# A change to a kernel

A Trainium2 kernel in Tile for eight cores. Each change is traced through the code before it is run; then its result is given, and at the end why.

## The inputs

From the reference program:

~~~python
D_MODEL = 1024
BATCH = 1
SEQ = 128
DEPTH = 1
DEC_BATCH = 1
DEC_SEQ = 2048
PAST_LEN = 128
GRID_W = 64
D_MIX = D_MODEL
A_W = D_MIX // 4
B_W = D_MIX // 4
B_GROUPS = 4
B_HD = B_W // B_GROUPS
CHUNK = 128
C_W = D_MIX // 2
C_HEADS = 8
C_HD = C_W // C_HEADS
WIN_ROWS = 8
WIN_COLS = 16
Q_BLOCK = WIN_COLS
K_BLOCK = 2 * WIN_COLS
N_COL_BLOCKS = GRID_W // Q_BLOCK
CONV_K = 3
ALPHA = (2 * DEPTH) ** 0.25
BETA = (8 * DEPTH) ** -0.25
ATTN_SCALE = C_HD ** -0.5
NEG_INF = -1e30
_BRANCH_WIDTHS = (A_W, A_W, A_W, A_W, B_W, B_W, B_W, C_W, C_W, C_W, C_W)
IN_W = sum(_BRANCH_WIDTHS)
SPLIT_POINTS = tuple(sum(_BRANCH_WIDTHS[:i + 1]) for i in range(len(_BRANCH_WIDTHS) - 1))
kernel_name = "hybrid_dit_conv_gmlp_natten_step"
_first_inputs = setup_float32
_narrow_inputs = setup_float32
~~~

The reference program's inputs, by name, type and shape, before any split over the cores:

~~~text
x_prompt: bfloat16 [1, 128, 1024]
x_sample: bfloat16 [1, 2048, 1024]
cache_k: bfloat16 [1, 1, 128, 8, 64]
cache_v: bfloat16 [1, 1, 128, 8, 64]
c: bfloat16 [1, 1024]
c_ctx: bfloat16 [1024]
w_ada: bfloat16 [1, 1024, 3072]
b_ada: bfloat16 [1, 3072]
w_in: bfloat16 [1, 1024, 3840]
conv_w: bfloat16 [1, 3, 256]
gmlp_ln_g: bfloat16 [1, 256]
gmlp_ln_b: bfloat16 [1, 256]
w_spatial: bfloat16 [1, 4, 128, 128]
b_spatial: bfloat16 [1, 4, 128]
rpb: bfloat16 [1, 8, 15, 31]
w_out: bfloat16 [1, 1024, 1024]
ln_g: bfloat16 [1, 1024]
ln_b: bfloat16 [1, 1024]
~~~

## The kernel

This version passes the check below. Parts that the changes do not touch are left out, as marked.

~~~python
from contextlib import ExitStack
import numpy as np
import ml_dtypes
import concourse.bass as bass
from concourse import mybir
from concourse.libnrt import PhysicalAddress
from concourse.replica_groups import get_dma_mask_from_physical, logical_to_physical_core_id
BF = mybir.dt.bfloat16
F32 = mybir.dt.float32
ALU = mybir.AluOpType
ACT = mybir.ActivationFunctionType
NEG = -1e30
ALPHA = 2 ** 0.25
SHARD = ("core_a", "core_b", "hbm")
def input_shard_spec():
    return {"w_ada": (None, None, SHARD), "b_ada": (None, SHARD)}
def _tables():
    offs = [0, -8, -8, -16]
    g = np.zeros((62, 4, 2, 47), np.float32)
    for h2 in range(2):
        for t in range(31):
            for j in range(4):
# ... lines 23 to 47 left out
def kernel(tc, ins, outs):
    nc = tc.nc
    P = 128
# ... lines 51 to 68 left out
    with sb as sb, wk as wk, pmm as pmm, ps_s as ps_s, ps_t as ps_t, ps_v as ps_v:
        def T(shape, dt=BF, name=None, pool=sb, **kw):
            return pool.tile(shape, dt, name=name, **kw)
        def mmps():
            return pmm.tile([P, 512], F32, name="mm")
        mhalf = T([P, 1], F32, name="mhalf")
        nc.vector.memset(mhalf[:], -0.5)
        QB = T([P, 4, 4, 4, 2, 16], name="QB")
        QP = T([P, 4, 2, 16], name="QP")
        BM = T([P, 4, 4, 512], name="BM")
# ... lines 79 to 92 left out
        nc.scalar.activation(dum[:], mhalf[:], ACT.Tanh)
        pid = nc.partition_id([mybir.EngineType.SP])
        xs = ins["x_sample"]
        xp = ins["x_prompt"]
# ... lines 97 to 111 left out
        def gsrc(kg):
            return bass.AP(tensor=gba.tensor, offset=gba.offset + kg * 8, ap=[list(gba.ap[0]), [1, 8], [47, 8], [1, 16]])
        bada = T([1, 384], name="bada")
        nc.gpsimd.dma_start(out=bada[:], in_=ins["b_ada"][:, :])
        blob = T([P, 128], name="blob")
        nc.gpsimd.dma_start(out=blob[:, 0:128], in_=c_blob[:, :])
        ident = blob[:, 0:128]
        nc.gpsimd.dma_start(out=gt[62:63].rearrange("p a b -> p (a b)"), in_=c_cmr[:, :])
        rp = T([60, 2, 31], name="rp")
        for hp in range(4):
            nc.gpsimd.dma_start(out=rp[hp * 15:(hp + 1) * 15, :, :],
                                in_=ins["rpb"][0, 2 * hp:2 * hp + 2].rearrange("h d t -> d h t"))
        win = ins["w_in"][0].rearrange("(k p) c -> p k c", p=P)
        W = {}
        wdma = {}
        def load_w(nm, c0, n, slot):
            W[nm] = T([P, 8, n], name=slot)
            wdma[nm] = nc.sync.dma_start(out=W[nm][:], in_=win[:, :, c0:c0 + n])
        W["k"] = T([P, 8, 512], name="w0")
        nc.sync.dma_start(out=W["k"][:, 0:4, :], in_=win[:, 0:4, 2304:2816])
        rowc = T([P, 50], name="rowc")
        nc.sync.dma_start(out=rowc[:], in_=c_row[bass.ds(pid, 1), :].rearrange("o f -> (o f)").partition_broadcast(P))
        rm = rowc[:, 0:48].rearrange("p (a b) -> p a b", a=4)
        ck = T([P, 512], name="ck")
        wsp = T([P, 4, P], name="wsp")
        wso = T([64, P], name="wso")
        def loads1():
            load_w("q", 1792, 512, "w2")
            load_w("v", 1280, 256, "wv")
            nc.sync.dma_start(out=ck[:], in_=ins["cache_k"][0, 0].rearrange("l h d -> l (h d)"))
            nc.sync.dma_start(out=wsp[:], in_=ins["w_spatial"][0].rearrange("g p q -> p g q"))
            for g in range(4):
                nc.sync.dma_start(out=wso[g * 16:(g + 1) * 16, :], in_=ins["w_spatial"][0, g, bass.ds(pid * 16, 16), :])
# ... lines 145 to 156 left out
        lnbp = T([P, 256], name="lnbp")
        wo, wo_dma = [None, None], {}
        def load_wo(h, slot):
            wo[h] = T([P, 8, 512], name=slot)
            wo_dma[h] = nc.sync.dma_start(out=wo[h][:], in_=ins["w_out"][0].rearrange("(k p) c -> p k c", p=P)[:, :, h * 512:(h + 1) * 512])
        def loads2():
            load_w("gc", 3328, 512, "w3")
            nc.sync.dma_start(out=cv[:], in_=ins["cache_v"][0, 0].rearrange("l h d -> l (h d)"))
            nc.sync.dma_start(out=lngb[:], in_=ins["gmlp_ln_g"][0, :].partition_broadcast(P))
            nc.sync.dma_start(out=lnbb[:], in_=ins["gmlp_ln_b"][0, :].partition_broadcast(P))
            load_w("gb", 1536, 256, "wgb")
        def loads3():
            load_w("u", 1024, 256, "wu")
            for c2 in range(2):
                nc.sync.dma_start(out=cw[:, c2, :], in_=ins["conv_w"][0, :, c2 * 128:(c2 + 1) * 128].rearrange("k c -> c k"),
                                  allow_slow_non_contiguous=True)
            nc.sync.dma_start(out=bsb[:], in_=ins["b_spatial"][:, :, :])
            nc.sync.dma_start(out=bso[:], in_=ins["b_spatial"][:, :, bass.ds(pid * 16, 16)])
            nc.sync.dma_start(out=pair[:], in_=c_pair[:, :].rearrange("p (a b) -> p a b", a=2))
        def loads4():
            for h in range(2):
                nc.sync.dma_start(out=xr[h * 64:(h + 1) * 64, :], in_=xs[0, bass.ds(pid * 256, 64), h * 512:(h + 1) * 512])
            nc.gpsimd.memset(xpr[:], 0.0)
            for q4 in range(4):
                nc.sync.dma_start(out=xpr[q4 * 32:q4 * 32 + 16, :], in_=xp[0, bass.ds(pid * 16, 16), q4 * 256:(q4 + 1) * 256])
            for dst, src in ((lng2, "ln_g"), (lnb2, "ln_b")):
                for h in range(2):
                    nc.sync.dma_start(out=dst[h * 64:(h + 1) * 64, :], in_=ins[src][0, h * 512:(h + 1) * 512].partition_broadcast(64))
            for dst, src in ((lngp, "ln_g"), (lnbp, "ln_b")):
                for h in range(4):
                    nc.sync.dma_start(out=dst[h * 32:(h + 1) * 32, :], in_=ins[src][0, h * 256:(h + 1) * 256].partition_broadcast(32))
        Z = T([P, 7200 + 3584], name="Z")
        land = [Z[:, o:o + 3584].rearrange("p (r c) -> p r c", r=7) for o in (7200, 0, 3584)]
        land = [None] + land
        every = T([P, 8, 6], F32, name="every")
        ev = every[:].rearrange("p r (b t) -> p (r b) t", t=2)
        evp = T([P, 1280], name="evp")
        KW = T([P, 3, 4, 256], name="KW")
        VB = T([P, 3, 4, 512], name="VB")
        recv = nc.dram_tensor("recv_buf", [8, P, 512], BF)
        gd = nc.dram_tensor("gate_buf", [2, 1024], BF)
        recvp = nc.dram_tensor("recvp_buf", [8, P, 256], BF)
        eps = 1e-5
        magic = float(0x5F3759DF + 1)
        I32 = mybir.dt.int32
        def rsqrt_dve(x, name):
            y = T([P, 1], F32, name="y_" + name, pool=wk)
            t = T([P, 1], F32, name="t_" + name, pool=wk)
            yi = y[:].bitcast(I32)
            nc.vector.tensor_scalar(out=yi, in0=x.bitcast(I32), scalar1=1, scalar2=-1, op0=ALU.logical_shift_right, op1=ALU.bitwise_xor)
            nc.vector.tensor_scalar(out=yi, in0=yi, scalar1=magic, scalar2=0.0, op0=ALU.add, op1=ALU.add)
            for _ in range(2):
                nc.vector.scalar_tensor_tensor(out=t[:], in0=y[:], scalar=x, in1=y[:], op0=ALU.mult, op1=ALU.mult)
                nc.vector.tensor_scalar(out=t[:], in0=t[:], scalar1=-0.5, scalar2=1.5, op0=ALU.mult, op1=ALU.add)
                nc.vector.tensor_tensor(out=y[:], in0=y[:], in1=t[:], op=ALU.mult)
            return y
        last_pow = [None]
        def rstd_of(mv, n, name):
            r = T([P, 1], F32, name="rstd_" + name, pool=wk)
            nc.vector.tensor_scalar(out=mv[:n, 1:2], in0=mv[:n, 1:2], scalar1=eps, scalar2=0.0, op0=ALU.add, op1=ALU.add)
            last_pow[0] = nc.gpsimd.tensor_tensor(out=r[:n], in0=mv[:n, 1:2], in1=mhalf[:n], op=ALU.pow).ins
            return r
        def stats(src, n, width, name):
            k = max(1, width // 512)
            st = T([P, k, 6], F32, name="st_" + name, pool=wk)
            for i in range(k):
                w = width // k
                nc.vector.bn_stats(out=st[:n, i, :], in_=src[:n, i * w:(i + 1) * w])
            mv = T([P, 2], F32, name="mv_" + name, pool=wk)
            nc.vector.bn_aggr(out=mv[:n], in_=st[:n].rearrange("p a b -> p (a b)"))
            return mv
        with tc.collective(replica_groups=[list(range(8))], sems=11,
                           shared_outs=[every[:].rearrange("p a b -> p (a b)"), evp[:], KW[:].rearrange("p a b c -> p (a b c)"),
                                        VB[:].rearrange("p a b c -> p (a b c)"),
                                        recv[:, :, :], recvp[:, :, :], Z[:]]) as cc:
            s_mod, s_p, s_k, s_v = cc.sems[:4]
            s_out = cc.sems[4:11]
            def arms(fn, eng=(mybir.EngineType.Pool,)):
                for arm in tc.SwitchCoreId(list(eng), n=128):
                    rank = arm.logical % 8
                    def send(dst, src, sem, r):
                        ph = logical_to_physical_core_id(arm.logical - rank + r, arm.node_id_4)
                        pa = PhysicalAddress.from_phys(ph, node_id=arm.node_id_4)
                        mask = get_dma_mask_from_physical(arm.pa.phys, ph)
                        cc.remote_dma(dst, src, remote_sem=sem, pid=pa.pnc, routing_id=pa.rid, dma_engine_mask=mask)
                    def incs(r):
                        ph = logical_to_physical_core_id(arm.logical - rank + r, arm.node_id_4)
                        return bin(get_dma_mask_from_physical(ph, arm.pa.phys)).count("1")
                    fn(rank, send, incs)
            man = tc.manual_schedule(engines={mybir.EngineType.DVE, mybir.EngineType.Pool, mybir.EngineType.PE})
            man.__enter__()
            rT = T([63, 60], name="rT")
            nc.vector.memset(rT[:], 1.0)
# ... lines 250 to 254 left out
            for b in range(3):
                nc.tensor.matmul(pm[b][:, 0:2], lhsT=bada[:, b * 128:(b + 1) * 128], rhs=one2[:, 0:2], start=True, stop=False)
            for kt in range(8):
                for b in range(3):
# ... lines 259 to 263 left out
            xns, mvs, rs_ = {}, {}, {}
            def xstat(idx, xt, n, mid=None, tail=True):
                st = T([P, 2, 6], F32, name="st_x", pool=wk, bufs=3)
                nc.vector.bn_stats(out=st[:n, 0, :], in_=xt[:n, 0:512])
                if mid:
                    mid()
                nc.vector.bn_stats(out=st[:n, 1, :], in_=xt[:n, 512:1024])
                if not tail:
                    return st
                xaggr(idx, st, n)
            def xaggr(idx, st, n):
                mv = T([P, 2], F32, name="mv_x", pool=wk, bufs=3)
                nc.vector.bn_aggr(out=mv[:n], in_=st[:n].rearrange("p a b -> p (a b)"))
                nc.vector.tensor_scalar(out=mv[:n, 1:2], in0=mv[:n, 1:2], scalar1=eps, scalar2=0.0, op0=ALU.add, op1=ALU.add)
                mvs[idx] = mv
            def xpow(idx, n):
                r = T([P, 1], F32, name="rx", pool=wk, bufs=3)
                nc.gpsimd.tensor_tensor(out=r[:n], in0=mvs[idx][:n, 1:2], in1=mhalf[:n], op=ALU.pow)
                rs_[idx] = r
            def xnorm(idx, xt, n, step=8):
                xn = T([P, 1024], name="xn", pool=wk, bufs=3)
                nc.vector.tensor_scalar(out=xn[:n], in0=xt[:n], scalar1=mvs[idx][:n, 0:1], scalar2=rs_[idx][:n], op0=ALU.subtract, op1=ALU.mult)
                out = []
                for a in range(0, 8, step):
                    pt = ps_t.tile([P, 1024], BF, name="pt")
                    for kt in range(a, a + step):
                        nc.tensor.transpose(pt[:, (kt - a) * n:(kt - a + 1) * n], xn[:n, kt * 128:(kt + 1) * 128], ident[:n, :n])
                    out.append(pt[:, :step * n].rearrange("p (k t) -> p k t", k=step))
                return out
            def modops():
                for b in range(3):
                    mi = nc.vector.tensor_copy(mod[:, 2 * b:2 * b + 2], pm[b][:, 0:2])
                k2 = nc.sync.dma_start(out=W["k"][:, 4:8, :], in_=win[:, 4:8, 2304:2816])
                load_w("vv", 2816, 512, "w1")
                for d in (k2, wdma["vv"]):
                    tc.add_manual_dep(d.ins, mi.ins.name, mybir.DependencyInfo(mybir.DependencyClass.Sync, mybir.DependencyReason.DATA), reason="pace")
                with tc.issue_after(wdma["vv"].ins):
                    loads1()
            xstat(0, x0, P)
# ... lines 303 to 309 left out
            warm = ps_v.tile([P, 512], F32, name="pv")
            def keep_warm(n):
                for _ in range(n):
                    nc.tensor.matmul(warm[:], lhsT=x0[:, 0:128], rhs=x0[:, 0:512], start=True, stop=True)
            keep_warm(2)
            nc.scalar.activation(xT[:, :, 1:129], v, ACT.Copy)
# ... lines 316 to 331 left out
            v2, = xnorm(2, x2, 20)
            cc.wait_inc(s_mod, inc, acquire=[every[:].rearrange("p a b -> p (a b)")])
            man.__exit__(None, None, None)
            nc.vector.tensor_scalar(out=ev[:, 8:16, :], in0=ev[:, 8:16, :], scalar1=1.0, scalar2=0.0, op0=ALU.add, op1=ALU.add)
            modc = ev
            hT = T([P, 8, 276], name="hT")
            def hmain(kt):
                if kt not in (2, 5):
                    nc.vector.tensor_scalar(out=hT[:, kt, 1:257], in0=xT[:, kt, 1:257], scalar1=modc[:, 8 + kt, 1:2], scalar2=modc[:, kt, 1:2], op0=ALU.mult, op1=ALU.add)
                else:
                    nc.scalar.activation(hT[:, kt, 1:257], xT[:, kt, 1:257], ACT.Identity, scale=modc[:, 8 + kt, 1:2], bias=modc[:, kt, 1:2])
# ... lines 343 to 355 left out
            def chmaj(w, c0, lo, n):
                p = mmps()
                for kt in range(8):
                    mm = nc.tensor.matmul(p[:, :n], lhsT=w[:, kt, c0:c0 + 128], rhs=hT[:, kt, lo:lo + n], start=(kt == 0), stop=(kt == 7))
                last_mm[0] = mm.ins
                return p
            TB = Z[:, 4256:6176].rearrange("p (r k) -> p r k", k=32)
            def bias_pre():
                with tc.issue_after(last_mm[0]):
                    ptr = ps_v.tile([P, 1024], BF, name="pv")
                    nc.tensor.transpose(ptr[:62, :60], rp[:].rearrange("p a b -> p (a b)"), ident[:60, :60])
                    nc.scalar.activation(rT[0:62, :], ptr[:62, :60], ACT.Copy)
            def bias_tables():
                scope = tc.issue_after(last_mm[0])
                scope.__enter__()
                for kg in range(4):
                    pb = ps_s.tile([P, 512], F32, name="S") if kg % 2 else mmps()
# ... lines 373 to 381 left out
            def kevac(hp, p):
                nc.scalar.activation(KW[:, 1, hp, :].rearrange("p (c r) -> p r c", r=4), p[:, 0:256].rearrange("p (r c) -> p r c", r=4), ACT.Copy)
# ... lines 384 to 391 left out
            for hp in (2, 3):
                kevac(hp, chmaj(W["k"], hp * 128, 1, 256))
            man = tc.manual_schedule(engines={mybir.EngineType.DVE})
            man.__enter__()
            nc.vector.tensor_tensor(out=hh[:, :, 0:2], in0=v2[:, :, 0:2], in1=modc[:, 8:16, 1:2].to_broadcast([P, 8, 2]), op=ALU.mult)
# ... lines 397 to 400 left out
            nc.vector.tensor_scalar(out=ghl[:].rearrange("p t k -> p k t"), in0=ev[:, 16:24, :], scalar1=1.0 / ALPHA, scalar2=0.0, op0=ALU.mult, op1=ALU.add)
            man.__exit__(None, None, None)
            bias_tables()
            k_last = last_mm[0]
            def send_k(rank, send, incs):
                src = KW[:, 1].rearrange("p a b -> p (a b)")
                send(KW[:, 0].rearrange("p a b -> p (a b)"), src, s_k, (rank + 1) % 8)
                send(KW[:, 2].rearrange("p a b -> p (a b)"), src, s_k, (rank + 7) % 8)
            arms(send_k)
            with tc.issue_after(wdma["q"].ins):
                loads2()
            for half in range(2):
# ... lines 413 to 416 left out
            for jj, half, k0, c0, n in ((1, 0, 0, 8, 24), (1, 1, 24, 0, 8), (2, 0, 0, 24, 8), (2, 1, 8, 0, 24)):
                with tc.issue_after(wdma["gb"].ins):
                    nc.sync.dma_start(out=VB[k0 * 4:(k0 + n) * 4, 1, jj, :], in_=VB[c0 * 4:(c0 + n) * 4, 1, 3 * half, :])
            def bm_op(eng, i, hp):
                return eng.tensor_tensor(
                    out=BM[:, i, hp, 0:384].rearrange("p (s c r) -> p s r c", s=3, r=4),
                    in0=TB[:, hp * 15 + 3 - i:hp * 15 + 15 - i, :].rearrange("p (s r) c -> p s r c", s=3),
                    in1=rm[:, i, :].rearrange("p (s r) -> p s r", s=3).unsqueeze(3).to_broadcast([P, 3, 4, 32]), op=ALU.add)
            with tc.issue_after(hv.ins):
                for i in range(2):
                    for hp in range(4):
                        bmi = bm_op(nc.vector, i, hp)
            for hp in range(4):
                bm3 = bm_op(nc.gpsimd, 3, hp)
            def send_v(rank, send, incs):
                src = VB[:, 1].rearrange("p a b -> p (a b)")
                send(VB[:, 0].rearrange("p a b -> p (a b)"), src, s_v, (rank + 1) % 8)
                send(VB[:, 2].rearrange("p a b -> p (a b)"), src, s_v, (rank + 7) % 8)
            arms(send_v)
            for hp in range(4):
# ... lines 437 to 441 left out
                for h2 in range(2):
# ... lines 443 to 445 left out
                    qpi = nc.vector.tensor_scalar(out=QP[sl, hp, h2, :], in0=p[sl, 258:274], scalar1=0.125, scalar2=0.0, op0=ALU.mult, op1=ALU.add)
                with tc.issue_after(qpi.ins):
                    bm2 = bm_op(nc.vector, 2, hp)
            with tc.issue_after(wdma["gb"].ins):
                loads3()
            tc.add_manual_dep(wdma["u"].ins, q1.ins.name, mybir.DependencyInfo(mybir.DependencyClass.Sync, mybir.DependencyReason.DATA), reason="pace")
            ckT = T([P, 4, P], name="ckT")
            scope = tc.issue_after(k_last)
            scope.__enter__()
            ptc = ps_t.tile([P, 1024], BF, name="pt")
# ... lines 456 to 458 left out
                nc.tensor.transpose(ptc[:, 512 + g * 128:640 + g * 128], wsp[:, g, :], ident[:])
            nc.scalar.activation(ckT[:], ptc[:, :512].rearrange("p (a b) -> p a b", a=4), ACT.Copy)
            wsT = T([P, 4, P], name="wsT")
            nc.scalar.activation(wsT[:], ptc[:, 512:].rearrange("p (a b) -> p a b", a=4), ACT.Copy)
            pto = ps_t.tile([P, 1024], BF, name="pt")
            nc.tensor.transpose(pto[:, :64], wso[:], ident[:64, :64])
            wsoT = T([P, 64], name="wsoT")
            nc.vector.tensor_copy(wsoT[:], pto[:, :64])
            nc.tensor.transpose(pto[:16, 128:256], ghl[:].rearrange("p t k -> p (t k)"), ident[:])
            gT = T([16, P], name="gT")
            nc.vector.tensor_copy(gT[:], pto[:16, 128:256])
            scope.__exit__(None, None, None)
            gate = T([P, 1024], name="gate")
            gatep = T([P, 256], name="gatep")
            gw = nc.sync.dma_start(out=gd[:, :].rearrange("t (k p) -> (t k) p", p=P), in_=gT[:])
            order = ExitStack()
            order.enter_context(tc.issue_after(gw.ins))
            load_w("a2", 512, 512, "w2")
            order.enter_context(tc.issue_after(wdma["a2"].ins))
            load_w("a1", 0, 512, "w1")
            order.enter_context(tc.issue_after(wdma["a1"].ins))
            gr = [nc.sync.dma_start(out=gate[:], in_=gd[1, :].partition_broadcast(P))]
            for q4 in range(4):
                gr.append(nc.sync.dma_start(out=gatep[q4 * 32:q4 * 32 + 32, :], in_=gd[0, q4 * 256:q4 * 256 + 256].partition_broadcast(32)))
            for d in gr:
                tc.add_manual_dep(d.ins, gw.ins.name, mybir.DependencyInfo(mybir.DependencyClass.Sync, mybir.DependencyReason.DATA), reason="gate rows")
            order.enter_context(tc.issue_after(gr[-1].ins))
            load_wo(0, "w0")
            order.close()
            man = tc.manual_schedule(engines={mybir.EngineType.PE, mybir.EngineType.Pool})
            man.__enter__()
            p = mmps()
            cuts = [[], [], [], []]
            for w, n, base in ((W["k"], 512, 0), (W["vv"], 512, 512), (W["v"], 256, 1024)):
                for g in range(4):
                    a, b = max(base, g * 320), min(base + n, g * 320 + 320)
                    if a < b:
                        cuts[g].append((w, a - base, a - g * 320, b - a))
            seq = []
            for g in range(4):
                at = 0
                for w, c0, o, n in cuts[g]:
                    for kt in range(8):
                        seq.append((at, g, kt, w, c0, o, n))
                        at += n
            for _, g, kt, w, c0, o, n in sorted(seq, key=lambda e: e[:3]):
                nc.tensor.matmul(p[g * 32:g * 32 + 32, o:o + n], lhsT=hT[:, kt, 244:276], rhs=w[:, kt, c0:c0 + n], start=(kt == 0), stop=(kt == 7), tile_position=(0, 32 * g))
            kvs = T([P, 320], name="kvs")
            kvc = nc.vector.tensor_copy(kvs[:], p[:, :320])
            def wait_k(rank, send, incs):
                n = incs((rank + 1) % 8) + incs((rank + 7) % 8)
                cc.wait_inc(s_k, n, acquire=[KW[:].rearrange("p a b c -> p (a b c)")])
            def wait_v(rank, send, incs):
                n = incs((rank + 1) % 8) + incs((rank + 7) % 8)
                cc.wait_inc(s_v, n, acquire=[VB[:].rearrange("p a b c -> p (a b c)")])
            arms(wait_k)
            inc = 0
            for g in range(4):
                inc += cc.remote_dma_broadcast_einops(evp[:, g * 320:g * 320 + 320], kvs[g * 32 + 15:g * 32 + 31, :], remote_sem=s_p, repeat="R p f -> S (R p) f")
            for b in (bm2, bm3):
                tc.add_manual_dep(kvc.ins, b.ins.name, mybir.DependencyInfo(mybir.DependencyClass.Sync, mybir.DependencyReason.DATA), reason="landing buffer free")
            yT = T([P, 8, 384], name="wada")
            with tc.issue_after(bmi.ins):
                nc.vector.tensor_copy(edge[:], rowc[:, 48:50])
                nc.vector.memset(yT[:, :, 274:290], 0.0)
            arms(wait_v)
            cc.wait_inc(s_p, inc, acquire=[evp[:], Z[:, 0:7200]])
            tgc = T([P, 4, 274], name="tgc")
            tgb = T([P, 2, 274], name="tgb")
            def silu2(out, p, n):
                th = T([P, 276], F32, name="th", pool=wk)
                nc.scalar.activation(th[:, :n], p[:, :n], ACT.Tanh, scale=0.5)
                nc.vector.scalar_tensor_tensor(out=out, in0=th[:, :n], scalar=1.0, in1=p[:, :n], op0=ALU.add, op1=ALU.mult)
            vln = T([P, 3, 256], name="vln")
            def gln(src, idx):
                mv = stats(src, P, 256, "g")
                nc.vector.tensor_scalar(out=mv[:, 1:2], in0=mv[:, 1:2], scalar1=eps, scalar2=0.0, op0=ALU.add, op1=ALU.add)
                r = rsqrt_dve(mv[:, 1:2], "g")
                n_ = T([P, 256], name="gn", pool=wk)
                nc.vector.tensor_scalar(out=n_[:], in0=src, scalar1=mv[:, 0:1], scalar2=r[:], op0=ALU.subtract, op1=ALU.mult)
                nc.vector.tensor_tensor(out=n_[:], in0=n_[:], in1=lngb[:], op=ALU.mult)
                nc.vector.tensor_tensor(out=vln[:, idx, :], in0=n_[:], in1=lnbb[:], op=ALU.add)
            with tc.issue_after(wo_dma[0].ins):
                load_wo(1, "w3")
            with tc.issue_after(wo_dma[1].ins):
                loads4()
            def gv(t):
                p = mmps()
                for kt in range(8):
                    nc.tensor.matmul(p[:, :256], lhsT=hT[:, kt, 1 + t * 128:129 + t * 128], rhs=W["v"][:, kt, :], start=(kt == 0), stop=(kt == 7))
                nc.scalar.activation(gvs[:, t, :], p[:, :256], ACT.Copy)
# ... lines 550 to 552 left out
            units, pvs = {}, {}
            last_ss = [None]
            dve_first = [None]
            last_pt = [None]
            def sm_front(u, S, bias, nk):
                nm = T([P, 1], F32, name="nm", pool=wk, bufs=4)
                sm = u["sm"] = T([P, 1], F32, name="sm", pool=wk, bufs=4)
                Pt = u["Pt"] = T([P, 512], name="Pt", pool=wk, bufs=3)
                if bias is not None:
                    ss = T([P, 512], F32, name="ss", pool=wk, bufs=3)
                    with ExitStack() as stk:
                        if dve_first[0] is not None:
                            stk.enter_context(tc.issue_after(dve_first[0]))
                        last_ss[0] = nc.vector.tensor_tensor_reduce(out=ss[:], in0=S[:, :512], in1=bias, scale=-1.0, scalar=3e38, op0=ALU.add, op1=ALU.min, accum_out=nm[:]).ins
                    nc.scalar.activation(Pt[:], ss[:], ACT.Exp, bias=nm[:], scale=-1.0, accum_out=sm[:])
                else:
                    nc.vector.tensor_reduce(out=nm[:], in_=S[:, :nk], axis=mybir.AxisListType.X, op=ALU.max, negate=True)
                    nc.scalar.activation(Pt[:, :nk], S[:, :nk], ACT.Exp, bias=nm[:], accum_out=sm[:])
                rs = T([P, 1], F32, name="rs", pool=wk, bufs=4)
                nc.vector.reciprocal(rs[:], sm[:])
                dg = u["dg"] = T([P, P], name="dg", pool=wk, bufs=4)
                nc.vector.tensor_scalar(out=dg[:], in0=ident, scalar1=rs[:], scalar2=0.5, op0=ALU.mult, op1=ALU.mult)
            def sm_tr(u, nk):
                pt = ps_t.tile([P, 512], F32, name="pt")
                for g in range(nk // 128):
                    nc.tensor.matmul(pt[:, g * 128:(g + 1) * 128], lhsT=u["Pt"][:, g * 128:(g + 1) * 128], rhs=u["dg"][:], start=True, stop=True)
                PT = u["PT"] = T([P, 512], name="PT", pool=wk, bufs=3)
                last_pt[0] = nc.scalar.activation(PT[:, :nk], pt[:, :nk], ACT.Copy).ins
            def att_S(k):
                i, hp = divmod(k, 4)
                u = units[k] = {}
                S = ps_s.tile([P, 512], F32, name="S")
                for j in range(4):
                    nc.tensor.matmul(S[j * 32:(j + 1) * 32, 0:384], lhsT=QB[:, hp, i, j].rearrange("p a b -> p (a b)"),
                                     rhs=KW[:, :, hp, blk[j] * 4:blk[j] * 4 + 128], start=True, stop=True, tile_position=(0, 32 * j))
                for j in range(4):
                    nc.tensor.matmul(S[j * 32:(j + 1) * 32, 384:512], lhsT=QB[:, hp, i, j].rearrange("p a b -> p (a b)"),
                                     rhs=ckT[:, hp, :], start=True, stop=True, tile_position=(0, 32 * j))
                sm_front(u, S, BM[:, i, hp, :], 512)
            def att_T(k):
                sm_tr(units[k], 512)
            def att_PV(k):
                i, hp = divmod(k, 4)
                PT = units[k]["PT"]
                if hp == 0:
                    pvs[i] = ps_v.tile([P, 4, P], F32, name="pv")
# ... lines 599 to 611 left out
            def chm(w, c0, lo, n, post):
                d = {}
                def half(a):
                    if a == 0:
                        d["p"] = mmps()
                    for kt in range(a * 4, a * 4 + 4):
                        nc.tensor.matmul(d["p"][:, :n], lhsT=W[w][:, kt, c0:c0 + 128], rhs=hT[:, kt, lo:lo + n], start=(kt == 0), stop=(kt == 7))
                    if a:
                        post(d["p"])
                return [(0.57, lambda: half(0)), (0.57, lambda: half(1))]
            def gb_post(c2):
                return lambda p: silu2(tgb[:, c2, :], p, 274)
            def u_post(c2):
                return lambda p: nc.vector.scalar_tensor_tensor(out=ug[:, c2, :], in0=p[:, :274], scalar=0.5, in1=tgb[:, c2, :], op0=ALU.mult, op1=ALU.mult)
            def a_chunks(c2):
                d = {}
                def p0(p):
                    d["ca"] = T([P, 276], name="ca", pool=wk)
                    nc.scalar.activation(d["ca"][:], p[:, :276], ACT.Copy)
                def p1(p):
                    z = T([P, 276], name="z", pool=wk)
                    nc.vector.tensor_tensor(out=z[:], in0=p[:, :276], in1=d["ca"][:], op=ALU.mult)
                    nc.vector.tensor_scalar(out=z[:, 0:259:258], in0=z[:, 0:259:258], scalar1=edge[:, 0:1], scalar2=0.0, op0=ALU.mult, op1=ALU.add)
                    nc.vector.tensor_scalar(out=z[:, 257:276:18], in0=z[:, 257:276:18], scalar1=edge[:, 1:2], scalar2=0.0, op0=ALU.mult, op1=ALU.add)
                    cv1 = d["cv1"] = T([P, 274], F32, name="cv1", pool=wk)
                    nc.scalar.activation(cv1[:], z[:, 0:274], ACT.Copy, scale=cw2[:, c2, 0:1])
                    nc.vector.scalar_tensor_tensor(out=cv1[:], in0=z[:, 1:275], scalar=cw2[:, c2, 1:2], in1=cv1[:], op0=ALU.mult, op1=ALU.add)
                    nc.vector.scalar_tensor_tensor(out=cv1[:], in0=z[:, 2:276], scalar=cw2[:, c2, 2:3], in1=cv1[:], op0=ALU.mult, op1=ALU.add)
                def p2(p):
                    d["tga"] = T([P, 274], name="tga", pool=wk)
                    silu2(d["tga"][:], p, 274)
                    nc.vector.tensor_tensor(out=d["tga"][:], in0=d["tga"][:], in1=d["cv1"][:], op=ALU.mult)
                def p3(p):
                    nc.vector.tensor_tensor(out=yT[:, c2, 0:274], in0=p[:, :274], in1=d["tga"][:], op=ALU.mult)
                return (chm("a2", c2 * 128, 0, 276, p0) + chm("a1", c2 * 128, 0, 276, p1)
                        + chm("a2", 256 + c2 * 128, 1, 274, p2) + chm("a1", 256 + c2 * 128, 1, 274, p3))
            def gmlp_mix(t, n, brow, rhs):
                p = mmps()
                for g2 in range(2):
                    for c2 in range(2):
                        o = p[g2 * 64:(g2 + 1) * 64, c2 * n:(c2 + 1) * n]
                        nc.tensor.matmul(o, lhsT=one2[:, 0:64], rhs=brow[:, 2 * c2 + g2, :], start=True, stop=False, tile_position=(0, 64 * g2))
                        nc.tensor.matmul(o, lhsT=vln[:, t, c2 * 128 + g2 * 64:c2 * 128 + g2 * 64 + 64], rhs=rhs(2 * c2 + g2), start=False, stop=True, tile_position=(0, 64 * g2))
                lo = (0, 128, 258)[t]
                nc.vector.tensor_tensor(out=yT[:, 2:4, lo:lo + n], in0=p[:, 0:2 * n].rearrange("p (c q) -> p c q", c=2), in1=ug[:, :, lo:lo + n], op=ALU.mult)
            def gm(t):
                if t < 2:
                    return (0.4, lambda: gmlp_mix(t, 128, bsb, lambda g: wsT[:, g, :]))
                return (0.2, lambda: gmlp_mix(2, 16, bso, lambda g: wsoT[:, g * 16:(g + 1) * 16]))
            pu = {}
            def prompt_k():
                kpT = pu["kpT"] = T([P, 4, P], name="kpT")
                ptk = ps_t.tile([P, 1024], BF, name="pt")
                for hp in range(4):
                    nc.tensor.transpose(ptk[:, hp * 128:(hp + 1) * 128], evp[:, hp * 128:(hp + 1) * 128], ident[:])
                nc.vector.tensor_copy(kpT[:], ptk[:, :512].rearrange("p (a b) -> p a b", a=4))
            def prompt_s():
                S = ps_s.tile([P, 512], F32, name="S")
                for hp in range(4):
                    nc.tensor.matmul(S[hp * 32:(hp + 1) * 32, 0:128], lhsT=QP[:, hp].rearrange("p a b -> p (a b)"), rhs=pu["kpT"][:, hp, :], start=True, stop=True, tile_position=(0, 32 * hp))
                sm_front(pu, S, None, 128)
            def prompt_pv():
                p = mmps()
                for hp in range(4):
                    nc.tensor.matmul(p[:, hp * 32:(hp + 1) * 32], lhsT=evp[:, 512 + hp * 128:640 + hp * 128], rhs=pu["PT"][:, hp * 32:(hp + 1) * 32], start=True, stop=True)
                for h2 in range(2):
                    sl = slice(h2 * 64, h2 * 64 + 64)
                    nc.vector.tensor_tensor(out=yT[sl, 4:8, 258:274], in0=p[sl, 0:128].rearrange("p (h a q) -> p h a q", h=4, a=2)[:, :, h2, :],
                                            in1=tgc[sl, :, 258:274], op=ALU.mult)
# ... lines 681 to 685 left out
            def ln_a(d, src, n):
                d["src"], d["n"] = src, n
                st = T([P, 6], F32, name="sto", pool=wk, bufs=3)
                nc.vector.bn_stats(out=st[:], in_=src)
                mv = d["mv"] = T([P, 2], F32, name="mvo", pool=wk, bufs=3)
                nc.vector.bn_aggr(out=mv[:], in_=st[:])
                last_mv[0] = nc.vector.scalar_tensor_tensor(out=mv[:, 1:2], in0=mv[:, 0:1], scalar=mv[:, 0:1], in1=mv[:, 1:2], op0=ALU.mult, op1=ALU.add).ins
            def ln_f(d, g_, b_, dst, cols, after_first=None):
                r, src, on = d["ms"][:, 3:4], d["src"], d["on"]
                with ExitStack() as stk:
                    for c in cols:
                        cs = slice(c, c + 256)
                        nc.vector.scalar_tensor_tensor(out=on[:, cs], in0=src[:, cs], scalar=d["ms"][:, 0:1], in1=g_[:, cs], op0=ALU.subtract, op1=ALU.mult)
                        if c == 0:
                            nc.vector.reciprocal(r, r)
                        lo = nc.vector.scalar_tensor_tensor(out=dst[:, cs], in0=on[:, cs], scalar=r, in1=b_[:, cs], op0=ALU.mult, op1=ALU.add)
                        stk.enter_context(tc.issue_after(lo.ins))
            def ln_b(d, k, g_, mode, b_=None, dst=None, cols=(0, 256)):
                src, n = d["src"], d["n"]
                pst = mmps()
# ... lines 706 to 725 left out
            def ln_c(d, g_, b_, dst):
                on, ms, src, n = d["on"], d["ms"], d["src"], d["n"]
                if d["mode"] == "act":
                    with tc.issue_after(last_pt[0]):
                        nc.scalar.activation(on[:, :n], src, ACT.Identity, scale=ms[:, 3:4], bias=ms[:, 4:5])
                    e = nc.vector if n == 512 else nc.gpsimd
                    e.tensor_tensor(out=on[:, :n], in0=on[:, :n], in1=g_[:, :n], op=ALU.mult)
                    last_yo[0] = e.tensor_tensor(out=dst, in0=on[:, :n], in1=b_[:, :n], op=ALU.add).ins
                else:
                    nc.vector.scalar_tensor_tensor(out=dst, in0=on[:, :n], scalar=ms[:, 3:4], in1=b_[:, :n], op0=ALU.mult, op1=ALU.add)
            wf = []
            yo = [T([P, 512], name="yo%d" % i) for i in range(4)]
            yp = T([P, 256], name="yp")
            rd = [{} for _ in range(5)]
            def row_chunks(i):
                xt = (x0, x1)[i // 2]
                c0 = (i % 2) * 64
                def part(kts, first):
# ... lines 744 to 746 left out
                    if first and i >= 1:
                        for h in range(2):
                            nc.tensor.matmul(p[h * 64:h * 64 + 64, :512], lhsT=ident[:, c0:c0 + 64], rhs=xt[:, h * 512:h * 512 + 512], start=True, stop=False, tile_position=(0, 64 * h))
                    for kt in kts:
                        for h in range(2):
                            nc.tensor.matmul(p[h * 64:h * 64 + 64, :512], lhsT=yT[:, kt, i * 64:i * 64 + 64], rhs=wf[h][:, kt, :], start=(kt == 0 and i == 0), stop=(kt == 7), tile_position=(0, 64 * h))
                    if 7 in kts:
                        if i < 2:
                            ys = T([P, 512], F32, name="xn", pool=wk, bufs=3)
                            if i == 0:
                                nc.vector.tensor_tensor(out=ys[:], in0=p[:, :512], in1=xr[:], op=ALU.add)
                                ln_a(rd[i], ys[:], 512)
                            else:
                                ln_a(rd[i], p[:, :512], 512)
                                nc.scalar.activation(ys[:], p[:, :512], ACT.Copy)
                                rd[i]["src"] = ys[:]
                            dve_first[0] = last_mv[0]
                        else:
                            ln_a(rd[i], p[:, :512], 512)
                return [(0.54, lambda: part([0], True)), (0.54, lambda: part([1, 2], False)), (0.27, lambda: part([3], False)), (0.53, lambda: part([4, 5], False)), (0.54, lambda: part([6, 7], False))]
            def row_fin(i):
                return (0.03, lambda: ln_b(rd[i], 0, lng2, ("act", "dve", "last", "last")[i]))
            def row_end(i):
                def f():
                    if i == 4:
                        ln_c(rd[4], lngp, lnbp, yp[:])
                    else:
                        ln_c(rd[i], lng2, lnb2, yo[i][:])
                    if i < 2:
                        finish([1, 4] if i else [0])
                return (0.0, f)
            def prompt_chunks():
                def part(kts):
# ... lines 780 to 782 left out
                    for kt in kts:
                        for q4 in range(4):
                            nc.tensor.matmul(p[q4 * 32:q4 * 32 + 32, 0:256], lhsT=yT[:, kt, 258:290], rhs=wo[q4 // 2][:, kt, (q4 % 2) * 256:(q4 % 2) * 256 + 256],
                                             start=(kt == 0), stop=(kt == 7), tile_position=(0, 32 * q4))
                    if 7 in kts:
                        rp_ = T([P, 256], F32, name="rp_", pool=wk)
                        nc.vector.tensor_tensor(out=rp_[:], in0=p[:, :256], in1=gatep[:], op=ALU.mult)
                        nc.vector.tensor_tensor(out=rp_[:], in0=xpr[:], in1=rp_[:], op=ALU.add)
                        ln_a(rd[4], rp_[:], 256)
                        dve_first[0] = last_mv[0]
                return [(0.6, lambda: part([0, 1])), (0.6, lambda: part([2, 3])), (0.6, lambda: part([4, 5])), (0.6, lambda: part([6, 7]))]
            prompt_fin = (0.03, lambda: ln_b(rd[4], 1, lngp, "act"))
            ov = outs[1][0].rearrange("(r i t) (h c) -> i h t r c", i=4, t=64, h=2)
            pov = outs[0][0].rearrange("(r t) (q c) -> q t r c", t=16, q=4)
            def finish(rows):
                def fin(rank, send, incs, rows=rows):
                    n = sum(incs(r) for r in range(1, 8))
                    if rank:
                        for i in rows:
                            if i == 4:
                                send(recvp[rank], yp[:], s_out[2], 0)
                            elif i >= 2:
                                for h in range(2):
                                    cs = slice(h * 256, h * 256 + 256)
                                    send(land[i][:, rank - 1, cs], yo[i][:, cs], s_out[2 * i - 1 + h], 0)
                            else:
                                send(land[1][:, rank - 1, :] if i else recv[rank], yo[i][:], s_out[i], 0)
                        return
                    if 4 in rows:
                        for q4 in range(4):
                            nc.gpsimd.dma_start(out=pov[q4, :, 0], in_=yp[q4 * 32:q4 * 32 + 16, :])
                        cc.wait_inc(s_out[2], n, acquire=[recvp[:, :, :]])
                        for q4 in range(4):
                            nc.gpsimd.dma_start(out=pov[q4, :, 1:8], in_=recvp[1:8, q4 * 32:q4 * 32 + 16, :].rearrange("r t c -> t r c"))
                        rows = rows[:1]
                    for i in rows:
                        for h in range(2):
                            e = nc.sync if i < 2 else nc.gpsimd
                            e.dma_start(out=ov[i, h, :, 0], in_=yo[i][h * 64:h * 64 + 64, :])
                    for i in rows:
                        if i < 2:
                            cc.wait_inc(s_out[i], n, acquire=[land[1] if i else recv[:, :, :]])
                            for h in range(2):
                                hs = slice(h * 64, h * 64 + 64)
                                nc.sync.dma_start(out=ov[i, h, :, 1:8], in_=land[1][hs] if i else recv[1:8, hs, :].rearrange("r t c -> t r c"))
                            continue
                        for h in range(2):
                            cs = slice(h * 256, h * 256 + 256)
                            cc.wait_inc(s_out[2 * i - 1 + h], n, acquire=[land[i][:, :, cs]])
                            for h2 in range(2):
                                nc.sync.dma_start(out=ov[i, h2, :, 1:8, cs], in_=land[i][h2 * 64:h2 * 64 + 64, :, cs])
                arms(fin, (mybir.EngineType.Pool, mybir.EngineType.SP))
            def gl(t):
                def f():
                    with tc.issue_after(last_ss[0]):
                        if t == 0:
                            nc.vector.tensor_scalar(out=cw2[:], in0=cw[:], scalar1=0.5, scalar2=0.0, op0=ALU.mult, op1=ALU.add)
                        gln(gvs[:, t, :] if t < 2 else evp[:, 1024:1280], t)
                return (0.0, f)
            A0, A1 = a_chunks(0), a_chunks(1)
            r0, r1, r2, r3, po = row_chunks(0), row_chunks(1), row_chunks(2), row_chunks(3), prompt_chunks()
            fills = chm("gb", 0, 1, 274, gb_post(0)) + chm("u", 0, 1, 274, u_post(0)) + [gl(0)]
            fills += chm("gb", 128, 1, 274, gb_post(1)) + chm("u", 128, 1, 274, u_post(1)) + [gl(1)] + A0[:4]
            fills += A0[4:6] + [gm(0)] + A0[6:] + [gl(2)] + A1[:4] + [(0.3, prompt_k), gm(1)] + A1[4:6] + [(0.15, prompt_s)] + A1[6:] + [gm(2)]
            fills += r0[:2] + [(0.1, lambda: sm_tr(pu, 128))] + r0[2:] + [(0.1, prompt_pv)]
            fills += po + [row_fin(0)] + r1[:2] + [prompt_fin, row_end(0)] + r1[2:]
            fills += r2[:1] + [row_end(4)] + r2[1:2] + [row_fin(1)] + r2[2:4] + [row_end(1)] + r2[4:]
            total = sum(w for w, _ in fills)
            fed = [0, 0.0]
            def feed(target):
                while fed[0] < len(fills) and fed[1] + fills[fed[0]][0] / 2 <= target * total:
                    w, f = fills[fed[0]]
                    f()
                    fed[0] += 1
                    fed[1] += w
            nc.sync.dma_start(out=outs[2][0, 0].rearrange("l h d -> l (h d)"), in_=evp[:, 0:512])
            nc.sync.dma_start(out=outs[3][0, 0].rearrange("l h d -> l (h d)"), in_=evp[:, 512:1024])
            def gc(hp):
                p = chmaj(W["gc"], hp * 128, 1, 274)
                silu2(tgc[:, hp, :], p, 274)
            gc(0)
# ... lines 864 to 870 left out
            for h in range(2):
                w = T([P, 32, P], name="gt") if h else T([P, 8, 512], name="w4")
                w = w[:].rearrange("p a b -> p (a b)").rearrange("p (k c) -> p k c", k=8)
                for kt in range(8):
                    nc.gpsimd.tensor_tensor(out=w[:, kt, :], in0=wo[h][:, kt, :], in1=gate[:, h * 512:h * 512 + 512], op=ALU.mult)
                wf.append(w)
            NU = 16
            for k in range(NU):
# ... lines 879 to 888 left out
            for n, (_, f) in enumerate(r3):
                f()
                if n == 2:
                    ln_b(rd[2], 0, lng2, "last", lnb2, yo[2], (0,))
                    ms, on = rd[2]["ms"], rd[2]["on"]
                    nc.vector.scalar_tensor_tensor(out=ms[:, 4:5], in0=ms[:, 0:1], scalar=-1.0, in1=ms[:, 3:4], op0=ALU.mult, op1=ALU.mult)
                    nc.scalar.activation(on[:, 256:512], rd[2]["src"][:, 256:512], ACT.Identity, scale=ms[:, 3:4], bias=ms[:, 4:5])
            with tc.issue_after(last_mv[0]):
                nc.vector.tensor_tensor(out=on[:, 256:512], in0=on[:, 256:512], in1=lng2[:, 256:512], op=ALU.mult)
                nc.vector.tensor_tensor(out=yo[2][:, 256:512], in0=on[:, 256:512], in1=lnb2[:, 256:512], op=ALU.add)
            ln_b(rd[3], 0, lng2, "last", lnb2, yo[3])
            man.__exit__(None, None, None)
            finish([2, 3])
~~~

## The check

Each version is built for the chip and then run in the instruction-level simulator with its race detector on. The run must end, and the outputs must be finite and agree with the reference within bounds. A version can fail by a data race, a semaphore race, a deadlock, NaN or inf, wrong values, a read of memory that it has not written, or a refusal by the build. The simulator fills memory that was never written with NaN and refuses most reads of bytes that still belong to an earlier tile. Tile gives a tile its slot at its first write; tiles of one tag take their slots in the order in which the code first writes them, while other ready work may be reordered; a deadlock over slots is found when the kernel is built.

## Change 1, to the kernel above

~~~diff
--- before.py
+++ after.py
@@ -125,7 +125,7 @@
         W = {}
         wdma = {}
         def load_w(nm, c0, n, slot):
-            W[nm] = T([P, 8, n], name=slot)
+            W[nm] = Z2 if slot == "w1" else T([P, 8, n], name=slot)
             wdma[nm] = nc.sync.dma_start(out=W[nm][:], in_=win[:, :, c0:c0 + n])
         W["k"] = T([P, 8, 512], name="w0")
         nc.sync.dma_start(out=W["k"][:, 0:4, :], in_=win[:, 0:4, 2304:2816])
@@ -187,13 +187,16 @@
                     nc.sync.dma_start(out=dst[h * 32:(h + 1) * 32, :], in_=ins[src][0, h * 256:(h + 1) * 256].partition_broadcast(32))
         Z = T([P, 7200 + 3584], name="Z")
         land = [Z[:, o:o + 3584].rearrange("p (r c) -> p r c", r=7) for o in (7200, 0, 3584)]
-        land = [None] + land
+        Z2 = T([P, 8, 512], name="Z2")
+        Z2f = Z2[:].rearrange("p a b -> p (a b)")
+        land = [Z2f[:, 0:3584].rearrange("p (r c) -> p r c", r=7)] + land
+        tok = T([P, 4], name="tok")
+        toks = T([P, 8, 4], name="toks")
         every = T([P, 8, 6], F32, name="every")
         ev = every[:].rearrange("p r (b t) -> p (r b) t", t=2)
         evp = T([P, 1280], name="evp")
         KW = T([P, 3, 4, 256], name="KW")
         VB = T([P, 3, 4, 512], name="VB")
-        recv = nc.dram_tensor("recv_buf", [8, P, 512], BF)
         gd = nc.dram_tensor("gate_buf", [2, 1024], BF)
         recvp = nc.dram_tensor("recvp_buf", [8, P, 256], BF)
         eps = 1e-5
@@ -225,12 +228,13 @@
             mv = T([P, 2], F32, name="mv_" + name, pool=wk)
             nc.vector.bn_aggr(out=mv[:n], in_=st[:n].rearrange("p a b -> p (a b)"))
             return mv
-        with tc.collective(replica_groups=[list(range(8))], sems=11,
+        with tc.collective(replica_groups=[list(range(8))], sems=12,
                            shared_outs=[every[:].rearrange("p a b -> p (a b)"), evp[:], KW[:].rearrange("p a b c -> p (a b c)"),
                                         VB[:].rearrange("p a b c -> p (a b c)"),
-                                        recv[:, :, :], recvp[:, :, :], Z[:]]) as cc:
+                                        Z2f, toks[:].rearrange("p a b -> p (a b)"), recvp[:, :, :], Z[:]]) as cc:
             s_mod, s_p, s_k, s_v = cc.sems[:4]
             s_out = cc.sems[4:11]
+            s_free = cc.sems[11]
             def arms(fn, eng=(mybir.EngineType.Pool,)):
                 for arm in tc.SwitchCoreId(list(eng), n=128):
                     rank = arm.logical % 8
@@ -471,20 +475,6 @@
             gate = T([P, 1024], name="gate")
             gatep = T([P, 256], name="gatep")
             gw = nc.sync.dma_start(out=gd[:, :].rearrange("t (k p) -> (t k) p", p=P), in_=gT[:])
-            order = ExitStack()
-            order.enter_context(tc.issue_after(gw.ins))
-            load_w("a2", 512, 512, "w2")
-            order.enter_context(tc.issue_after(wdma["a2"].ins))
-            load_w("a1", 0, 512, "w1")
-            order.enter_context(tc.issue_after(wdma["a1"].ins))
-            gr = [nc.sync.dma_start(out=gate[:], in_=gd[1, :].partition_broadcast(P))]
-            for q4 in range(4):
-                gr.append(nc.sync.dma_start(out=gatep[q4 * 32:q4 * 32 + 32, :], in_=gd[0, q4 * 256:q4 * 256 + 256].partition_broadcast(32)))
-            for d in gr:
-                tc.add_manual_dep(d.ins, gw.ins.name, mybir.DependencyInfo(mybir.DependencyClass.Sync, mybir.DependencyReason.DATA), reason="gate rows")
-            order.enter_context(tc.issue_after(gr[-1].ins))
-            load_wo(0, "w0")
-            order.close()
             man = tc.manual_schedule(engines={mybir.EngineType.PE, mybir.EngineType.Pool})
             man.__enter__()
             p = mmps()
@@ -505,6 +495,20 @@
                 nc.tensor.matmul(p[g * 32:g * 32 + 32, o:o + n], lhsT=hT[:, kt, 244:276], rhs=w[:, kt, c0:c0 + n], start=(kt == 0), stop=(kt == 7), tile_position=(0, 32 * g))
             kvs = T([P, 320], name="kvs")
             kvc = nc.vector.tensor_copy(kvs[:], p[:, :320])
+            order = ExitStack()
+            order.enter_context(tc.issue_after(gw.ins))
+            load_w("a2", 512, 512, "w2")
+            order.enter_context(tc.issue_after(wdma["a2"].ins))
+            load_w("a1", 0, 512, "w1")
+            order.enter_context(tc.issue_after(wdma["a1"].ins))
+            gr = [nc.sync.dma_start(out=gate[:], in_=gd[1, :].partition_broadcast(P))]
+            for q4 in range(4):
+                gr.append(nc.sync.dma_start(out=gatep[q4 * 32:q4 * 32 + 32, :], in_=gd[0, q4 * 256:q4 * 256 + 256].partition_broadcast(32)))
+            for d in gr:
+                tc.add_manual_dep(d.ins, gw.ins.name, mybir.DependencyInfo(mybir.DependencyClass.Sync, mybir.DependencyReason.DATA), reason="gate rows")
+            order.enter_context(tc.issue_after(gr[-1].ins))
+            load_wo(0, "w0")
+            order.close()
             def wait_k(rank, send, incs):
                 n = incs((rank + 1) % 8) + incs((rank + 7) % 8)
                 cc.wait_inc(s_k, n, acquire=[KW[:].rearrange("p a b c -> p (a b c)")])
@@ -806,7 +810,7 @@
                                     cs = slice(h * 256, h * 256 + 256)
                                     send(land[i][:, rank - 1, cs], yo[i][:, cs], s_out[2 * i - 1 + h], 0)
                             else:
-                                send(land[1][:, rank - 1, :] if i else recv[rank], yo[i][:], s_out[i], 0)
+                                send(land[i][:, rank - 1, :], yo[i][:], s_out[i], 0)
                         return
                     if 4 in rows:
                         for q4 in range(4):
@@ -821,10 +825,10 @@
                             e.dma_start(out=ov[i, h, :, 0], in_=yo[i][h * 64:h * 64 + 64, :])
                     for i in rows:
                         if i < 2:
-                            cc.wait_inc(s_out[i], n, acquire=[land[1] if i else recv[:, :, :]])
+                            cc.wait_inc(s_out[i], n, acquire=[land[i]])
                             for h in range(2):
                                 hs = slice(h * 64, h * 64 + 64)
-                                nc.sync.dma_start(out=ov[i, h, :, 1:8], in_=land[1][hs] if i else recv[1:8, hs, :].rearrange("r t c -> t r c"))
+                                nc.sync.dma_start(out=ov[i, h, :, 1:8], in_=land[i][hs])
                             continue
                         for h in range(2):
                             cs = slice(h * 256, h * 256 + 256)
@@ -844,8 +848,15 @@
             fills = chm("gb", 0, 1, 274, gb_post(0)) + chm("u", 0, 1, 274, u_post(0)) + [gl(0)]
             fills += chm("gb", 128, 1, 274, gb_post(1)) + chm("u", 128, 1, 274, u_post(1)) + [gl(1)] + A0[:4]
             fills += A0[4:6] + [gm(0)] + A0[6:] + [gl(2)] + A1[:4] + [(0.3, prompt_k), gm(1)] + A1[4:6] + [(0.15, prompt_s)] + A1[6:] + [gm(2)]
+            freed = []
+            def free_z2():
+                nc.gpsimd.tensor_copy(tok[:], yT[:, 1, 0:4])
+                freed.append(cc.remote_dma_broadcast_einops(toks[:], tok[:], remote_sem=s_free, repeat="R p f -> S p R f"))
+            def own_z2():
+                cc.wait_inc(s_free, freed[0], acquire=[toks[:].rearrange("p a b -> p (a b)"), Z2f], block_collective=True)
+            fills += [(0.0, free_z2)]
             fills += r0[:2] + [(0.1, lambda: sm_tr(pu, 128))] + r0[2:] + [(0.1, prompt_pv)]
-            fills += po + [row_fin(0)] + r1[:2] + [prompt_fin, row_end(0)] + r1[2:]
+            fills += po + [row_fin(0)] + r1[:2] + [prompt_fin, (0.0, own_z2), row_end(0)] + r1[2:]
             fills += r2[:1] + [row_end(4)] + r2[1:2] + [row_fin(1)] + r2[2:4] + [row_end(1)] + r2[4:]
             total = sum(w for w, _ in fills)
             fed = [0, 0.0]
~~~

### Trace

1. The hunks in order.
   - `load_w` returns the fixed tile `Z2` for slot "w1".
   - `Z2` ([128, 8, 512] bf16, 8 KiB per partition), its flat view `Z2f`, `tok` and `toks` are new; `land[0]` becomes `Z2f[:, 0:3584]`; DRAM `recv` goes.
   - `sems` goes 11 to 12, `shared_outs` gains `Z2f` and `toks`, and `s_free` is `cc.sems[11]`.
   - The block loading a2, a1, gate rows and `wo[0]` moves below the prompt k/v matmuls and `kvc`.
   - In `finish`, send, wait and read for rows 0 and 1 use `land[i]`.
   - `free_z2` and `own_z2` enter `fills`, each of weight 0.

2. Names. `load_w` is defined before `Z2`. The first call with slot "w1" is `load_w("vv", 2816, 512, "w1")` inside `modops`, after `Z2 = T(...)`, so the closure is bound. `load_w("q", ..., "w2")` does not evaluate `Z2`. Both "w1" users have n = 512, so the shape fits. All printed uses of `recv` are replaced; `recvp` keeps its tensor.

3. Semaphores. `s_out = cc.sems[4:11]` has indices 0 to 6. Rows 0 and 1 use 0 and 1, the prompt uses 2, row 2 uses 3 and 4, row 3 uses 5 and 6. Index 11 is outside that slice and outside `[:4]`. `s_free` has one incrementing broadcast per core and one wait, so no other increment can meet that wait.

4. Does a1 overwrite vv too early? Both names now mean the same bytes, so Tile's write-after-read tracking must see the vv reads first in code order. The last printed reader is the `seq` loop: `(W["vv"], 512, 512)` gives cuts in g = 1 (columns 512 to 640), g = 2 (640 to 960) and g = 3 (960 to 1024). That loop now stands above `load_w("a1", 0, 512, "w1")`. In the old place the a1 load would have preceded these matmuls and they would have read a1 weights; the move is what closes that. The earlier vv projection (lines 413 to 416, left out) is also above it.

5. Does the move starve something on SP? The moved loads wait for PE to finish reading q, vv and k. Those prompt matmuls need hT and weights loaded before, none of them queued behind the a1 load. `manual_schedule` there names PE and Pool; SP is not in it. No cycle appears. The gate reads keep their explicit dependency on `gw`.

6. When is `Z2` finished with on a core? Readers of a1 are `chm("a1", c2*128, ...)` and `chm("a1", 256 + c2*128, ...)` for c2 = 0, 1. The fill order is A0[:4], A0[4:6], A0[6:], A1[:4], A1[4:6], A1[6:]. The last a1 group is A1[6:], whose post is `p3` with c2 = 1, writing `yT[:, 1, 0:274]`. `free_z2` copies `yT[:, 1, 0:4]`, inside that write. `p3` reads PSUM that the last a1 matmul wrote; the Trainium skill's TensorE page says MATMULs start and complete in program order, so every a1 matmul is complete by then. The token cannot leave early.

7. Token transfer. `tok` is [128, 4] bf16, written on Pool from SBUF to SBUF, legal since no PSUM is touched. "R p f -> S p R f" yields per core [128, 8, 4], which is `toks`. Each rank fills its own R slot, so the eight writes are disjoint. Nobody reads `toks`, so no unwritten byte matters. `toks` has a tag of its own, so early arrivals land on no other tile.

8. Could a peer write rank 0's `Z2` before rank 0 is done? A sender reaches `send(land[i][:, rank - 1, :], ...)` for i = 0 through `row_end(0)`, which calls `finish([0])`. The fill before it is `own_z2`: `cc.wait_inc(s_free, freed[0], acquire=[..., Z2f], block_collective=True)`. `freed[0]` is the broadcast's own returned count, the same idiom as `s_p` and its `inc`. Taking the full count covers rank 0's token. In addition, `acquire` of `Z2f` orders the later remote write, whose destination is in `Z2f`, behind the wait. Row 1 and the prompt target other buffers: `land[1]` is Z columns 7200 to 10784, without any printed local use, and `recvp` is DRAM.

9. Deadlock across cores? On each core's Pool, `free_z2` precedes `own_z2`; between them come at most Pool operations of `prompt_fin` and `row_fin(0)` (`ln_b` partly left out). The token depends on local engine work and the earlier `s_mod`, `s_p`, `s_k`, `s_v` exchanges, none of which needs another core to pass `own_z2`. Every core sends before waiting, so no ring of waits forms. Of the Pool work ahead of the token, the `wf` products read only `wo` and `gate`.

10. `feed`. Weight 0 leaves `total` as it was, and list order puts `free_z2` before `own_z2`, so `freed[0]` exists. The call sites of `feed` are left out (lines 879 to 888).

11. Receive side. Senders 1 to 7 fill `land[0][:, 0..6, :]`, 7 * 512 = 3584 columns, all of `land[0]`. Rank 0 waits for n = sum of `incs(r)` over 1 to 7 on `s_out[0]`, then reads `land[0][hs]`, [64, 7, 512], into `ov[0, h, :, 1:8]`, which is t, r, c = [64, 7, 512]. Row r goes to slot r - 1, matching 1:8. For i = 1 the same expression was already used. All read bytes are written.

12. Space. The tag "w1" loses 8 KiB and `Z2` takes 8 KiB; `tok` and `toks` add 8 and 64 bytes before padding. The total cannot be formed, but the growth is tiny unless a left-out line still uses tag "w1".

13. Weighing. No fault was met. The riskiest access is the peers' remote write of row 0 into rank 0's `Z2`, which holds a1 weights until late; it is closed by `own_z2`'s wait on `s_free`, fed by a token taken from `p3`'s result. The residual doubt is how the builder treats `block_collective=True`, which no printed line shows elsewhere. The version is expected to pass.

Verdict before the run: it passes the check (chance of passing: 79 in 100).

### Result

The version passed the check.

## Why change 1 passed

A near version failed with a data race:

~~~text
concourse.bass_interp.WorkerRaceCondition: Worker process crashed during simulation: 1 (exit code 1)
Worker 1 raised bass_rust.RaceCondition: Multi-core race on Z2_179: prior op issued by core 0, current op issued by core 4 (detected on core 0)
WRITE(Z2_179) without proper synchronization with prior op READ(Z2_179) which is core 0 PE instruction #845, but this WRITE is only synchronized with core 0 PE instructions through #456.
Prior Instruction I-4767 :  PE Ldweights in=[dt.bfloat16@Z2_179_set+1536:[[4096, 128], [1, 128]]] tile_size=(128, 128) tile_position=(0, 0)  layer=timed_kernel
[cut]
~~~

From that version to this one (the hunks that bear on the fault; 2 others are left out):

~~~diff
--- before.py
+++ after.py
@@ -854,5 +854,5 @@
                 freed.append(cc.remote_dma_broadcast_einops(toks[:], tok[:], remote_sem=s_free, repeat="R p f -> S p R f"))
             def own_z2():
-                cc.wait_inc(s_free, freed[0], acquire=[toks[:].rearrange("p a b -> p (a b)"), Z2f])
+                cc.wait_inc(s_free, freed[0], acquire=[toks[:].rearrange("p a b -> p (a b)"), Z2f], block_collective=True)
             fills += [(0.0, free_z2)]
             fills += r0[:2] + [(0.1, lambda: sm_tr(pu, 128))] + r0[2:] + [(0.1, prompt_pv)]
~~~

The riskiest access is a peer's `send(land[i][:, rank - 1, :], yo[i][:], s_out[i], 0)` for row 0. It writes core 0's `Z2`, which held the a1 weights until the last a1 group in `A1[6:]`. The token from `free_z2` is copied from `yT[:, 1, 0:4]`, which `p3` writes after that group, so it cannot leave early. What remains is that every sender must actually wait for it.

The line that does this is `cc.wait_inc(s_free, freed[0], ..., block_collective=True)`. The deciding rule is a settled fact about the tool. By default this `wait_inc` executes nothing, and `acquire=` holds this core's own later accesses to the listed buffers; the destination of a `cc.remote_dma` on another core is not one. With `block_collective=True` it runs as a Pool wait and holds this collective's later sends. `own_z2` stands before `row_end(0)`, whose `finish([0])` sends.

The near version had the same wait and the same `acquire`, without the flag. Its message names a write issued by core 4 against core 0's PE instruction #845, an Ldweights of `Z2_179`, with the write synchronized only through #456. Offset 1536 is 3 * 512, which is kt = 3, c0 = 0: likely the a1 weights in `A0[2:4]`. Core 4's send had not been held for core 0's token. No chip run is shown.

The trace in hindsight. The forecast was right. Step 8 decided it, naming the correct line but partly for a wrong cause. Its words "`acquire` of `Z2f` orders the later remote write, whose destination is in `Z2f`, behind the wait" are false: `acquire` holds this core's own later accesses, and the destination of a `cc.remote_dma` on another core is not one; the near version had that same `acquire` and still raced. The flag alone holds the send.

Step 13 left `block_collective=True` as its open doubt; the pass and the near version's race settle it for the simulator. Step 6 stands: the token follows the last a1 read. Steps 4, 9 and 10 rested partly on left-out lines: the earlier vv projection, `ln_b` and the call sites of `feed`.

To carry over. When a `cc.remote_dma` is to overwrite a peer's buffer that the peer still reads, and nothing that the send reads is itself ordered behind the wait on the peer's token, check that the sender's `cc.wait_inc` on that token carries `block_collective=True`; naming the destination in `acquire=` does not hold a `cc.remote_dma` into another core's memory.
